# A change to a kernel

A Trainium2 kernel in raw Bass. Each change is traced through the code before it is run; then its result is given, and at the end why.

## The inputs

From the reference program:

~~~python
D_MODEL = 1024
BATCH = 1
SEQ = 256
DEPTH = 2
N_HEADS = 16
HEAD_DIM = D_MODEL // N_HEADS
D_FF = ((8 * D_MODEL // 3 + 127) // 128) * 128
CONV_WIDTH = 3
Q_BLOCK = 128
N_MIXERS = 2
N_MOD = 6
RMS_EPS = 1e-6
N_SB_LAYERS = (DEPTH + 1) // 2
N_FOX_LAYERS = DEPTH // 2
GRID_W = 64
CTX_LEN = 256
N_MIXERS_2 = 4
NORM_EPS = 1e-6
ROPE_THETA = 10000.0
HEAD_DIM_2 = 64
BLOCK = 128
NEG_INF = -1e30
DIFF_HEADS = D_MODEL // (2 * HEAD_DIM_2)
DIFF_V_DIM = 2 * HEAD_DIM_2
DIFF_QK_WIDTH = 2 * DIFF_HEADS * HEAD_DIM_2
DIFF_V_WIDTH = DIFF_HEADS * DIFF_V_DIM
SHORT_CONV_W = 3
WIN_Q_HEADS = D_MODEL // HEAD_DIM_2
WIN_KV_HEADS = 4
WIN_GROUP = WIN_Q_HEADS // WIN_KV_HEADS
WINDOW = 128
SPAN = BLOCK + 2 * WINDOW
CONF_CONV_W = 31
D_FF_2 = -(-(8 * D_MODEL) // (3 * 256)) * 256
_drawn_inputs = setup_inputs
def setup_inputs(seed=0):
    out = dict(first_inputs(seed))
    for name, value in second_inputs(seed + 1).items():
        if name != "x":
            out[name + "_2"] = value
    return out
def setup_inputs(seed=0):
    import zlib
    import numpy as np
    out = dict(_drawn_inputs(seed))
    spreads = {}
    factors = {'g_ffn_post': 2.685,
     'b_conv': 6.979,
     'norm2_2': 3.083,
     'diff_q_norm_2': 8.0,
     'diff_k_norm_2': 8.0,
     'diff_lam_q1_2': 64.0,
     'diff_lam_k1_2': 64.0,
     'diff_lam_q2_2': 8.0,
     'diff_lam_k2_2': 8.0,
     'diff_subln_2': 5.291}
    for name, (base, spread) in spreads.items():
        noise = np.random.default_rng([zlib.crc32(name.encode()), seed]).standard_normal(out[name].shape)
        drawn = base * np.exp(spread * noise) if base else spread * noise
        out[name] = jnp.asarray(drawn.astype(out[name].dtype))
    for name, factor in factors.items():
        out[name] = (out[name] * factor).astype(out[name].dtype)
    return out
~~~

## The kernel

This version passes the check below. Parts that the changes do not touch are left out, as marked.

~~~python
import numpy as np
from contextlib import ExitStack
import concourse.bass as bass
from concourse import mybir
D, S, FF, H, P = 1024, 256, 2816, 16, 128
KT, FT = D // P, FF // P
EPS = 1e-6
NRAW, NSPL = 4, 6
LAYERS = 4
LAM_INIT = 0.8 - 0.6 * float(np.exp(-0.3 * 0))
NEG = -1e30
SM = {}
# ... lines 13 to 29 left out
def _order():
    start = {}
    for l in range(LAYERS):
# ... lines 33 to 37 left out
                _chunk(f"qkv{l}", 8 + i, ("v", l, 2 * i), ("v", l, 2 * i + 1))
                if l == 0 and i < 3:
                    _chunk("qk0", i, ("qk", i))
            if l == 1:
                _chunk("wfg", 0, ("fg",))
            for j in range(1 - l, 4):
                _chunk(f"qkv{l}", j, ("q", l, j, 0), ("q", l, j, 1))
                _chunk(f"qkv{l}", 4 + j, ("k", l, j, 0), ("k", l, j, 1))
        elif l == 2:
            for g in range(6):
                half, kind = g // 3, g % 3
                for q in range(2):
                    _chunk("qkv2", 4 * kind + 2 * half + q, ("d", g, q, 0), ("d", g, q, 1))
        else:
            for j in range(4):
                for n, name in ((4, "c"), (8, "u"), (0, "b")):
                    _chunk("qkv3", n + j, (name, j, 0), (name, j, 1))
        for i in range(4):
            _chunk(f"wo{l}", i, ("wo", l, 2 * i), ("wo", l, 2 * i + 1))
        start["ffn", l] = len(HALF)
        for j in range(11):
            _chunk(f"gate{l}", j, ("gate", l, j, 0), ("gate", l, j, 1))
            _chunk(f"up{l}", j, ("up", l, j, 0), ("up", l, j, 1))
        for i in range(11):
            _chunk(f"down{l}", i, ("down", l, 2 * i), ("down", l, 2 * i + 1))
    start["mix", LAYERS] = len(HALF)
    return start
START = _order()
NH = len(HALF)
CHUNK_OF = {n: (c, n - halves[0]) for c, (_, _, halves) in enumerate(CHUNKS) for n in halves}
STEPS_FIRST = [(0, p, j) for q in range(4) for p in (1, 0) for j in (2 * q, 2 * q + 1)]
def rows_of(l, p):
    return [0] if l < 2 else [1, 2] if l == 2 and p < 2 else [1]
LO_AHEAD = {0: START["mix", 0] + 14, 1: START["mix", 1] + 15}
HEAD_STEPS = (17, H + 4)
HEADS_AFTER = {}
for _l in range(2):
    for _i in range(16):
        if _i >= 4:
            HEADS_AFTER[LO_AHEAD[_l] + _i] = [(_l, _i - 4)]
    HEADS_AFTER[LO_AHEAD[_l] + 15] += [(_l, s) for s in range(12, HEAD_STEPS[_l])]
UNITS = [2 if g % 3 == 0 else 4 for g in range(6)]
UNIT_LIST = [(g, t) for g in range(6) for t in range(UNITS[g])]
SLOTS = len(UNIT_LIST) + 10
for _u in range(SLOTS):
    _done = sum(1 for u in range(min(_u + 1, len(UNIT_LIST))) if UNIT_LIST[u][1] == UNITS[UNIT_LIST[u][0]] - 1)
# ... lines 84 to 91 stand in the diff
    def heads(l, first, last):
        return [("head", l, s) for s in range(first, last)]
    def halves(first, last):
        return [("lo", n) for n in range(first, last)]
    _spread([(0, 2), (0, 3)], [("head", 0, s + d) for s in range(0, 12, 2) for d in (0, 1, 1)])
# ... lines 97 to 109 stand in the diff
def _order_of_steps():
    steps = list(STEPS_FIRST)
    for n in range(NH):
        steps += MODS_AT.get(("lo", n), [])
        for place in HEADS_AFTER.get(n, []):
            steps += MODS_AT.get(("head", *place), [])
    return steps
STEP_AT, FIN_AT = {}, {}
def _mod_counts():
    for l, p, j in _order_of_steps():
        for c in rows_of(l, p):
            STEP_AT[l, p, j, c] = len(STEP_AT) + 1
            if (l, p) in ((0, 0), (0, 1)):
                if p == 0 and j % 2:
                    FIN_AT[0, 1, j // 2] = 3 * (j // 2) + 3
            elif j == 7:
                before = max(FIN_AT.values())
                FIN_AT[l, p, c] = before + (2 if p in (1, 4) or (p in (2, 5) and l < 2) else 1)
_mod_counts()
GATES = [(l, p) for l in range(LAYERS) for p in (2, 5)]
GATE_OUT, GATE_IN = {}, {}
def _gate_loads():
    for gate, after, then in (
            ((0, 2), ("wo", 0, 6), ("gate", 0, 0, 0)), ((0, 5), ("down", 0, 14), ("down", 0, 18)),
            ((1, 2), ("q", 1, 3, 0), ("k", 1, 3, 0)), ((1, 5), ("down", 1, 14), ("down", 1, 18)),
            ((2, 2), ("d", 4, 0, 0), ("d", 5, 0, 0)), ((2, 5), ("down", 2, 14), ("down", 2, 18)),
            ((3, 2), ("c", 2, 0), ("c", 3, 0)), ((3, 5), ("down", 3, 16), ("down", 3, 20))):
        GATE_OUT["w", CHUNK_OF[HALF[after]][0]] = gate
        GATE_IN["w", CHUNK_OF[HALF[then]][0]] = gate
_gate_loads()
START_LOADS = {("w", CHUNK_OF[HALF["v", 0, 2 * q - 2]][0]): [("mod", 0, 1, q), ("mod", 0, 0, q)] for q in (1, 2, 3)}
START_PLACE = {item: i for i, item in enumerate(sum(START_LOADS.values(), []))}
FETCHES = []
FETCH_OF = {}
def _fetches():
    def want(item):
        if item not in FETCH_OF and item not in START_PLACE:
            FETCH_OF[item] = len(FETCHES)
            FETCHES.append(item)
    want(("mod", 0, 1, 0))
    want(("mod", 0, 0, 0))
    for n in range(NH):
        want(("w", CHUNK_OF[n][0]))
        for place in [("lo", n)] + [("head", *p) for p in HEADS_AFTER.get(n, [])]:
            for l, p, j in MODS_AT.get(place, []):
                want(("mod", l, p, j // 2))
_fetches()
SUMS_OUT = ("w", CHUNK_OF[HALF["k", 1, 2, 0]][0])
SUMS_IN = {FETCHES[FETCH_OF[SUMS_OUT] + i]: i for i in range(4)}
def build(nc, A, out):
    f32, f32r = mybir.dt.float32, mybir.dt.float32r
    ALU, ACT, AX = mybir.AluOpType, mybir.ActivationFunctionType, mybir.AxisListType
    stack = ExitStack()
    with stack:
        def sb(name, shape, dt=f32):
            return stack.enter_context(nc.sbuf_tensor(name, shape, dt))
        def sem(name):
            return stack.enter_context(nc.semaphore(name))
        with nc.sbuf_tensor("begin", [P, 14336], f32) as begin:
            pass
        with nc.sbuf_tensor("att", [P, 10240], f32) as att, nc.sbuf_tensor("oHL", [P, 2, KT, S], f32r) as oHL:
            pass
        aHL = sb("aHL", [P, 2, FT, S], f32r)
        sb("fill", [P, 14336 - 2 * FT * S], f32)
        raw = sb("raw", [P, NRAW, 2048])
# ... lines 175 to 181 stand in the diff
        xn = sb("xn", [P, 2, D])
        prod = sb("prod", [P, D], mybir.dt.bfloat16)
        tmp = sb("tmp", [P, 7, 512])
        sm = sb("sm", [P, NSM])
        modc = sb("modc", [P, 26, 8])
        ident = sb("ident", [P, P])
        ones = sb("ones", [P, P])
        tri_neg = sb("tri_neg", [P, P])
        ones_neg = sb("ones_neg", [P, P])
        st = sb("st", [P, 256])
        rope = sb("rope", [P, 4, 2, 64])
        kgt = sb("kgt", [P, 64])
        lamc = sb("lamc", [P, 4])
        subln = sb("subln", [P, P])
        phalf = sb("phalf", [P, 1])
        epsc = sb("epsc", [P, 1])
        ncum = sb("ncum", [H, S])
        mat = stack.enter_context(nc.psum_tensor("mat", [P, 8, 512], f32))
        s_raw = [sem(f"s_raw{i}") for i in range(NRAW)]
        s_first, s_start = sem("s_first"), [sem(f"s_start{i}") for i in range(len(START_PLACE))]
        s_small, s_x, s_tab, s_subln, s_ctx, s_out = (sem(n) for n in (
            "s_small", "s_x", "s_tab", "s_subln", "s_ctx", "s_out"))
        s_cin = [sem(f"s_cin{i}") for i in range(3)]
        s_half, s_prod, s_tile, s_tr, s_trc, s_gate_row = (sem(n) for n in (
            "s_half", "s_prod", "s_tile", "s_tr", "s_trc", "s_gate_row"))
        s_mem, s_const, s_c, s_spare, s_xn1 = (sem(n) for n in ("s_mem", "s_const", "s_c", "s_spare", "s_xn1"))
        s_hi, s_lo, s_tma, s_tmd, s_hh, s_hl = (sem(n) for n in ("s_hi", "s_lo", "s_tma", "s_tmd", "s_hh", "s_hl"))
        s_sq, s_pow, s_pow0, s_row = (sem(n) for n in ("s_sq", "s_pow", "s_pow0", "s_row"))
        s_step, s_mod, s_take, s_gate_out, s_gate_in = (sem(n) for n in (
            "s_step", "s_mod", "s_take", "s_gate_out", "s_gate_in"))
        s_v, s_qk, s_o, s_oh, s_ol = (sem(n) for n in ("s_v", "s_qk", "s_o", "s_oh", "s_ol"))
        s_sc, s_cum, s_turn, s_val = (sem(n) for n in ("s_sc", "s_cum", "s_turn", "s_val"))
        s_log, s_exp, s_w = (sem(n) for n in ("s_log", "s_exp", "s_w"))
        s_min, s_sp, s_max, s_nrm = (sem(n) for n in ("s_min", "s_sp", "s_max", "s_nrm"))
        s_mk, s_sel = (sem(n) for n in ("s_mk", "s_sel"))
        s_cumb = [sem(f"s_cumb{i}") for i in range(4)]
        s_sums, s_bm = sem("s_sums"), sem("s_bm")
        s_fg, s_fga, s_tabs, s_lamv, s_lame = (sem(n) for n in ("s_fg", "s_fga", "s_tabs", "s_lamv", "s_lame"))
        s_dev, s_dsq, s_dred, s_drs, s_dn, s_ropp, s_ropv, s_qkt, s_qke = (sem(n) for n in (
            "s_dev", "s_dsq", "s_dred", "s_drs", "s_dn", "s_ropp", "s_ropv", "s_qkt", "s_qke"))
        s_csq, s_cpow, s_crow, s_ctm, s_ctd, s_ch, s_cl = (sem(n) for n in (
            "s_csq", "s_cpow", "s_crow", "s_ctm", "s_ctd", "s_ch", "s_cl"))
        s_dsc, s_dmax, s_dexp, s_comb, s_dturn, s_dw, s_dval = (sem(n) for n in (
            "s_dsc", "s_dmax", "s_dexp", "s_comb", "s_dturn", "s_dw", "s_dval"))
        s_xo, s_xsq, s_xpow, s_xnorm, s_feat = (sem(n) for n in ("s_xo", "s_xsq", "s_xpow", "s_xnorm", "s_feat"))
        s_pad, s_cev, s_pb, s_cv, s_cm = (sem(n) for n in ("s_pad", "s_cev", "s_pb", "s_cv", "s_cm"))
        s_gate, s_gconv, s_silu, s_mul, s_ah, s_al = (sem(n) for n in (
# ... lines 229 to 235 stand in the diff
        v01 = att[:, 4096:6144].rearrange("p (t d) -> p t d", t=2)
        kT2 = att[:, 2048:6144].rearrange("p (k t) -> p k t", k=8)
        v2 = att[:, 6144:10240].rearrange("p (t d) -> p t d", t=4)
        cx = begin[:, 11264:13312].rearrange("p (t d) -> p t d", t=2)
        zs = [att[:, 6144 + 384 * i:6144 + 384 * i + 384] for i in range(4)]
        ws = [att[:, 6144 + 384 * i:6144 + 384 * i + 384] for i in range(4, 10)]
        def forget_w(h):
            return ws[h % 3]
        def forget_mask(h):
            return ws[3 + h % 3]
        def forget_sums_of(four):
            if four < 2:
                return xn[:, four, :]
            return tmp[:, 4 * four - 8:4 * four - 6, :].rearrange("p a b -> p (a b)")
        def forget_sums(h):
            return forget_sums_of(h // 4)[:, 256 * (h % 4):256 * (h % 4) + 256]
        tab_rope, tab_qkg, tab_lam = xn[:, 0, 0:512], xn[:, 0, 512:768], xn[:, 0, 768:1024]
        tab_prod = xn[:, 1, 0:128]
        start_loads = [begin[:, 2048 * i:2048 * i + 2048] for i in (0, 1, 2, 4, 5, 6)]
        pads = att[:, 0:1032].rearrange("p (b i t) -> p b i t", b=2, i=2)
        one_row = ones[0:H, 0:1].to_broadcast([H, S])
        pe, act, dve, pool, sp = nc.tensor, nc.scalar, nc.vector, nc.gpsimd, nc.sync
        def bank(b):
            return mat[:, b, :]
        def two(v):
            return v.rearrange("p (a b) -> p a b", a=2)
        BY_TILE = (2, 4)
        PARTED = (1, 2, 3)
        PARTED_BANKS = (5, 0, 2)
        def parted_bank(j, up):
            return PARTED_BANKS[(2 * j + up) % 3]
        def parted_count(l, j):
            return 11 * (l - PARTED[0]) + j
        def high_part(b):
            return mat[:, b:b + 2, 0:256]
        def low_part(b):
            return mat[:, b:b + 2, 256:512]
        def row_bank(l, p):
            return bank(4) if l in PARTED and p == 5 else bank(6)
        CTX_BANK = (5, 7, 4, 6)
        MOD_ROW = [6 * (b // 2) + 3 * (b % 2) for b in range(8)]
        MOD_AT = [0] + [max(FIN_AT[b // 2, 3 * (b % 2) + i, rows_of(b // 2, 3 * (b % 2) + i)[0]] for i in range(2))
                        for b in range(1, 8)]
        CTX_ROW, CTX_AT = 24, max(FIN_AT[2, 0, 2], FIN_AT[2, 1, 2])
        def post_stat(b, t, c):
# ... lines 281 to 301 left out
        for b in range(9):
# ... lines 303 to 330 left out
            if b == 0:
                for kt in range(KT):
# ... lines 333 to 402 left out
        def sync_program():
            sp.dma_start(cB[:, 0, :], A["crow"][0:1, :].to_broadcast([P, D])).then_inc(s_cin[0], 16)
            for f, item in enumerate(FETCHES):
# ... lines 406 to 442 left out
                    sp.dma_start(sm[:, :], A["smalls"]).then_inc(s_small, 16)
                if item == ("w", CHUNK_OF[HALF["v", 0, KT - 1]][0]):
                    sp.wait_ge(s_tr, 2)
                    sp.dma_start(tab_rope, A["rope"]).then_inc(s_tab, 16)
                    sp.dma_start(tab_qkg, A["qkg"].to_broadcast([P, 256])).then_inc(s_tab, 16)
                    sp.dma_start(tab_lam, A["lam"].to_broadcast([P, 256])).then_inc(s_tab, 16)
                    sp.dma_start(subln[:, :], A["subln"].to_broadcast([P, P])).then_inc(s_subln, 16)
                if item == ("w", CHUNK_OF[HALF["q", 0, 2, 0]][0]):
                    for c in (1, 2):
                        sp.dma_start(cB[:, c, :], A["crow"][c:c + 1, :].to_broadcast([P, D])).then_inc(s_cin[c], 16)
                if item == SUMS_OUT:
                    sp.wait_ge(s_fg, 5)
                    sp.dma_start(A["sums"], ncum[:, :]).then_inc(s_sums, 16)
                    sp.wait_ge(s_sums, 16)
                if item in SUMS_IN:
                    four = SUMS_IN[item]
                    sp.dma_start(forget_sums_of(four), A["sums"].rearrange("(f h) t -> f (h t)", h=4)[four:four + 1, :]
                                 .to_broadcast([P, D])).then_inc(s_cumb[four], 16)
                if item == ("w", CHUNK_OF[HALF["gate", 1, 2, 0]][0]):
                    sp.wait_ge(s_half, HALF["wo", 1, KT - 1] + 1)
                    sp.dma_start(cx, A["ctx"].rearrange("o (t p) d -> p (o t) d", p=P)).then_inc(s_ctx, 16)
            sp.wait_ge(s_row, ROW[8, "c01"])
            sp.dma_start(out[0, 0:P, :], x[:, 0, :]).then_inc(s_out, 16)
            for c in range(2):
                sp.wait_ge(s_row, ROW[8, f"c1{c}"])
                sp.dma_start(out[0, P:2 * P, 512 * c:512 * c + 512], x[:, 1, 512 * c:512 * c + 512]).then_inc(s_out, 16)
            sp.wait_ge(s_out, 48)
        def split_weights(n):
            return whi[:, n % NSPL, :], wlo[:, n % NSPL, :]
        def gate_row(l, p):
            pe.wait_ge(s_mod, FIN_AT[l, p, rows_of(l, p)[0]])
            pe.transpose(row_bank(l, p)[0:8, 0:P], modc[:, 6 * l + p, :], ident[:, :]).then_inc(s_gate_row, 1)
        def boundary_product(first, b, ahead):
            for late in range(2):
                for i in range(2):
                    n = first + i
                    if late == 0:
                        pe.wait_ge(s_lo, n + 1)
                    wh, wl = (w.rearrange("p (k n) -> p k n", k=8) for w in split_weights(n))
                    o = bank(b)[:, 256 * i:256 * i + 256]
                    for k in range(4 * late, 4 * late + 4):
                        if i == 0 and k % 2 == 0:
                            pe.wait_ge(s_hl, max(HL[ahead, t, k // 2] for t in range(2)))
                        pe.matmul(o, wh[:, k, :], hH[:, k, :], start=(k == 0 and i == 0), stop=False)
                        pe.matmul(o, wh[:, k, :], hL[:, k, :], start=False, stop=False)
# ... lines 488 to 499 stand in the diff
                    n = first + i
                    if late == 0:
                        pe.wait_ge(s_lo, n + 1)
                    wh, wl = (w.rearrange("p (k n) -> p k n", k=8) for w in split_weights(n))
                    for k in range(4 * late, 4 * late + 4):
                        if i == 0 and k % 2 == 0:
                            pe.wait_ge(s_hl, max(HL[ahead, t, k // 2] for t in range(2)))
                        m = parted_step(bank(b + i), wh[:, k, :], wl[:, k, :], k)
                    if late:
                        m.then_inc(s_half, 1)
        def parted_product(first, b):
            for i in range(2):
                n = first + i
                pe.wait_ge(s_lo, n + 1)
                wh, wl = (w.rearrange("p (k n) -> p k n", k=8) for w in split_weights(n))
                for k in range(KT):
                    m = parted_step(bank(b + i), wh[:, k, :], wl[:, k, :], k)
                m.then_inc(s_half, 1)
        def feature_product(first, b, between=None, tiles=2):
            for i in range(tiles):
                n = first + i
                pe.wait_ge(s_lo, n + 1)
                wh, wl = (w.rearrange("p (k n) -> p k n", k=8) for w in split_weights(n))
                o = bank(b)[:, 256 * i:256 * i + 256]
                for k in range(KT):
                    pe.matmul(o, wh[:, k, :], hH[:, k, :], start=(k == 0), stop=False)
                    pe.matmul(o, wh[:, k, :], hL[:, k, :], start=False, stop=False)
                    m = pe.matmul(o, wl[:, k, :], hH[:, k, :], start=False, stop=(k == KT - 1))
                m.then_inc(s_half, 1)
                if i == 0 and between:
                    between()
        def token_order(nk, groups, split=2):
            k0 = 0
            for i, n in enumerate(groups):
                ks = range(k0, k0 + 2 * n)
                k0 += 2 * n
                if i == len(groups) - 1 and split:
                    for t in range(2):
                        yield from ((k, t, c) for c in range(2) for k in ks) if t < split else ((k, t) for k in ks)
                elif n == 1 and k0 < nk:
                    yield from ((k, t) for k in ks for t in range(2))
                else:
                    yield from ((k, t) for t in range(2) for k in ks)
        def token_product(*args, **kwargs):
            for _ in token_parts(*args, **kwargs):
                pass
        def token_parts(halves, nk, order, sH, sL, ready, then=None):
            for k, t, *half in order:
                n = halves[k]
# ... lines 549 to 553 left out
                wh, wl = split_weights(n)
                left, low = sH[:, k, P * t:P * t + P], sL[:, k, P * t:P * t + P]
                for c in chunks:
                    pe.matmul(bank(2 * t + c), left, wh[:, 512 * c:512 * c + 512], start=(k == 0), stop=False)
                for c in chunks:
                    pe.matmul(bank(2 * t + c), left, wl[:, 512 * c:512 * c + 512], start=False, stop=False)
                for c in chunks:
                    m = pe.matmul(bank(2 * t + c), low, wh[:, 512 * c:512 * c + 512], start=False,
# ... lines 562 to 569 left out
        def transposes(b, t, first, last, copy=0):
            for p in range(first, last + 1):
# ... lines 572 to 598 left out
        def tensor_program():
            pe.wait_ge(s_const, 1)
            for t in range(2):
# ... lines 602 to 605 left out
                for k in range(KT):
                    m = pe.transpose(start_tile(k)[:, P * t:P * t + P], xn[:, t, P * k:P * k + P], ident[:, :])
                m.then_inc(s_tr, 1)
            for l in range(LAYERS):
# ... lines 610 to 623 left out
                order = token_order(KT, [1, 1, 1, 1] if l == 2 else [1, 1, 2])
# ... lines 625 to 630 left out
                wo = token_parts(range(HALF["wo", l, 0], HALF["wo", l, 0] + KT), KT, order, oH, oL, o_ready)
# ... lines 632 to 640 left out
                for j in range(11):
                    if l in PARTED:
# ... lines 643 to 661 left out
                def a_ready(k, t):
# ... lines 663 to 666 left out
                    if k == 0 and l in PARTED:
# ... lines 668 to 674 left out
        def start_product(q):
# ... lines 676 to 679 left out
            wh, wl = (w.rearrange("p (k n) -> p k n", k=2) for w in split_weights(n))
            for i in range(2):
                k = 2 * q + i
                pe.wait_ge(s_hl, k + 1)
                for f in range(4):
                    o = bank((4, 7)[f // 2])[:, 256 * (f % 2):256 * (f % 2) + 256]
                    ws = slice(P * f, P * f + P)
                    pe.matmul(o, wh[:, i, ws], hH[:, k, :], start=(k == 0 and f % 2 == 0), stop=False)
                    pe.matmul(o, wh[:, i, ws], hL[:, k, :], start=False, stop=False)
                    m = pe.matmul(o, wl[:, i, ws], hH[:, k, :], start=False, stop=(k == KT - 1 and f % 2 == 1))
            m.then_inc(s_half, 1)
        def tensor_causal(l, wo):
# ... lines 692 to 699 left out
            v = token_parts([HALF["v", l, k] for k in range(KT)], KT, token_order(KT, [3, 1] if l else [1, 1, 1, 1], 0), hH, hL,
# ... lines 701 to 859 left out
        def tensor_unit(u):
            g, t = UNIT_LIST[u]
            tt, o = t % 2, bank(unit_bank(u))
            sH, sL = (hH, hL) if t < 2 else (oH, oL)
# ... lines 864 to 867 left out
            for i in range(4):
# ... lines 869 to 875 left out
                wh, wl = (w.rearrange("p (k n) -> p k n", k=2) for w in split_weights(n))
                for j in range(2):
                    k = 2 * i + j
                    left, low = sH[:, k, P * tt:P * tt + P], sL[:, k, P * tt:P * tt + P]
                    pe.matmul(o, left, wh[:, j, :], start=(k == 0), stop=False)
                    pe.matmul(o, left, wl[:, j, :], start=False, stop=False)
                    m = pe.matmul(o, low, wh[:, j, :], start=False, stop=(k == KT - 1))
# ... lines 883 to 973 left out
        def hi(count=1):
            for n in range(done_hi[0], min(done_hi[0] + count, NH)):
                c, h = CHUNK_OF[n]
                f = FETCH_OF["w", c]
                act.wait_ge(s_raw[f % NRAW], 16 * (f // NRAW + 1))
                if n >= NSPL:
                    act.wait_ge(s_half, n - NSPL + 1)
                act.activation(whi[:, n % NSPL, :], raw[:, f % NRAW, 1024 * h:1024 * h + 1024], ACT.Copy).then_inc(s_hi, 1)
            done_hi[0] = min(done_hi[0] + count, NH)
# ... lines 983 to 988 left out
        def scalar_pair(b, t, *pairs):
            for p in pairs:
# ... lines 991 to 994 left out
                for j in range(2):
                    kt, row = 2 * p + j, MOD_ROW[b]
                    y = hH[:, kt, P * t:P * t + P] if both else tmp[:, 2 * t + p // 2, 256 * (p % 2) + P * j:][:, 0:P]
# ... lines 998 to 1002 left out
        def scalar_high(b, t, *pairs):
            for p in pairs:
# ... lines 1005 to 1008 left out
                act.activation(hH[:, 2 * p:2 * p + 2, P * t:P * t + P], pair_tile(t, p), ACT.Copy).then_inc(s_hh, 1)
        def wait_product(engine, b, t, c):
            if t == 1 and (c == 1 or b in BY_TILE):
                engine.wait_ge(s_half, START["ffn", (b - 1) // 2] if b % 2 else START["mix", b // 2])
            else:
                engine.wait_ge(s_prod, PROD[b, t, c])
        def scalar_square(b, kind, t, c):
            whole = kind == "o" and b in BY_TILE and t == 1
            cs = slice(0, 1024) if whole else slice(512 * c, 512 * c + 512)
            if kind == "o":
                wait_product(act, b, t, c)
                src, y = (mat[:, 2:4, :], two(xn[:, 1, :])) if whole else (bank(2 * t + c), xn[:, t, cs])
# ... lines 1021 to 1036 left out
        def scalar_boundary(b, early=0):
            low = b <= 4
            if low:
                scalar_square(b, "o", 0, 0)
                hi(early)
                scalar_square(b, "o", 0, 1)
                hi(early)
# ... lines 1044 to 1063 left out
            hi(4)
        def scalar_by_tile(b):
            scalar_square(b, "o", 0, 0)
            scalar_square(b, "o", 0, 1)
            hi(1)
            scalar_square(b, "x", 0, 0)
            scalar_square(b, "x", 0, 1)
            hi(1)
# ... lines 1072 to 1075 left out
            if b == 2:
                hi(1)
            scalar_pair(b, 0, 2)
            scalar_high(b, 0, 2)
            if b == 2:
                scalar_square(b, "x", 1, 0)
                scalar_square(b, "x", 1, 1)
                hi(1)
            scalar_pair(b, 0, 3)
            scalar_high(b, 0, 3)
            if b == 4:
                scalar_square(b, "x", 1, 0)
                scalar_square(b, "x", 1, 1)
                hi(1)
# ... lines 1090 to 1093 left out
            if b == 4:
                hi(1)
        def start_rows(k):
            return tmp[:, k // 2, 256 * (k % 2):256 * (k % 2) + 256]
        def scalar_program():
# ... lines 1099 to 1105 left out
            hi(1)
            act.wait_ge(s_tr, 2)
            for q in range(4):
# ... lines 1109 to 1114 left out
                for k in (2 * q, 2 * q + 1):
                    act.wait_ge(s_tma, k + 1)
                    act.activation(hH[:, k, :], start_rows(k), ACT.Copy).then_inc(s_hh, 1)
                if q == 0:
                    hi(1)
                    act.activation(tmp[:, 3, :], bank(7), ACT.Copy).then_inc(s_spare, 1)
                if q < 3:
                    hi(3)
                    if q == 2:
                        hi(1)
            for l in range(LAYERS):
# ... lines 1126 to 1131 left out
                if l in (0, 3):
                    hi(2 if l == 0 else 4)
# ... lines 1134 to 1138 left out
                if l == 1:
                    hi(6)
# ... lines 1141 to 1146 left out
                    hi(12)
                else:
                    hi(18)
# ... lines 1150 to 1153 left out
        def scalar_causal(l):
            if l == 1:
                hi(6)
            else:
                hi(2)
                act.wait_ge(s_half, HALF["qk", 3] + 1)
                for n, dst in enumerate((qT, kT)):
                    act.activation(dst[:, 0:2, :], two(bank((4, 7)[n])), ACT.Copy, scale=(0.125 if n == 0 else 1.0)
                                   ).then_inc(s_qk, 1)
                hi(2)
            for t in range(2):
                if t == 0:
                    act.wait_ge(s_prod, PROD["v", l])
                else:
                    act.wait_ge(s_half, HALF["v", l, KT - 1] + 1)
                act.activation(two(v01[:, t, :]), mat[:, 2 * t:2 * t + 2, :], ACT.Copy).then_inc(s_v, 1)
                hi(1)
            if l == 0:
                act.preload_act_table_set("natural_log_exp_and_others")
            else:
                hi(1)
# ... lines 1175 to 1182 left out
            for j in range(1 - l, 4):
# ... lines 1184 to 1186 left out
                for n, dst in enumerate((qT, kT)):
                    hi(1)
# ... lines 1189 to 1191 left out
                    act.activation(dst[:, 2 * j:2 * j + 2, :], two(bank(4 if n == 0 else 7)), ACT.Copy,
                                   scale=(0.125 if n == 0 else 1.0)).then_inc(s_qk, 1)
                    hi(1)
# ... lines 1195 to 1199 left out
            while l == 1 and at < H + 4:
                step(at)
                if at >= 16:
                    hi(1)
# ... lines 1204 to 1265 left out
        def scalar_differential():
            for u in range(SLOTS):
                if u == 2:
                    gate_taken(2, 2)
                if 0 < u < len(UNIT_LIST) and ends_group(u - 1):
                    hi(2)
                if 0 < u <= len(UNIT_LIST):
                    scalar_unit(u - 1)
                if u == len(UNIT_LIST):
                    scalar_diff_out(0)
                    scalar_diff_out(1)
                    hi(2)
# ... lines 1278 to 1282 left out
                if ends_group(u):
                    hi(2)
# ... lines 1285 to 1290 left out
                if 25 <= u < 29:
                    hi(1)
# ... lines 1293 to 1342 left out
        def scalar_diff_out(i):
            act.wait_ge(s_feat, i + 1)
            act.activation(oH[:, 2 * i:2 * i + 2, :], two(bank(OUT_BANK[i])), ACT.Copy).then_inc(s_oh, 1)
# ... lines 1346 to 1352 left out
                    if m == 0 and n >= 3:
                        act.wait_ge(s_xsq, n - 2)
                    if m == 1 and n >= 1:
                        act.wait_ge(s_comb, 3 * (n - 1) + 3)
                    act.activation(second_map() if m else weights_tile(n), bank(4 + m), ACT.Exp,
                                   bias=diff_stat(n, m), accum_out=diff_stat(n, 2 + m)).then_inc(s_dexp, 1)
            n = step_at(position - 1)
            if n is not None:
                act.wait_ge(s_dturn, n + 1)
                act.activation(weights_tile(n), bank(6), ACT.Copy).then_inc(s_dw, 1)
            n = step_at(position - 2)
            if n is not None:
                act.wait_ge(s_dval, n + 1)
                act.activation(diff_out(n), bank(7)[:, 0:P], ACT.Identity, scale=diff_stat(n, 4)).then_inc(s_xo, 1)
                act.wait_ge(s_xo, n + 1)
                act.activation(weights_tile(n)[:, 0:P], diff_out(n), ACT.Square, accum_out=diff_stat(n, 7)).then_inc(s_xsq, 1)
                scalar_power(diff_stat(n, 7), 128, s_xsq, n + 1, s_xpow, 2 * n + 1)
        def scalar_short_conv():
            for j in range(4):
                hi(1)
                act.wait_ge(s_half, HALF["c", j, 1] + 1)
                if j >= 2:
                    act.wait_ge(s_pb, j - 1)
                act.activation(tmp[:, 4 + j % 2, :], bank((4, 7)[(3 * j) % 2]), ACT.Copy).then_inc(s_cev, 1)
                hi(4)
                act.wait_ge(s_cm, j + 1)
                act.activation(oH[:, 2 * j:2 * j + 2, :], two(tmp[:, j % 3, :]), ACT.Copy).then_inc(s_oh, 1)
                hi(1)
        def gate_low(j):
            return two(tmp[:, 3 + j % 2, :])
        def up_low(j):
            return two(tmp[:, 5 + j % 2, :])
        def scalar_parted(l, j):
            i, y = parted_count(l, j), tmp[:, j % 3, :]
            if i >= 2:
                act.wait_ge(s_gsum, i - 1)
            if l < 2 and j >= 2:
                act.wait_ge(s_gconv, 2 * (11 * l + j - 1))
            act.activation(gate_low(j), low_part(parted_bank(j, 0)), ACT.Copy).then_inc(s_glow, 1)
            hi(1)
            act.wait_ge(s_gsum, i + 1)
            if l < 2:
                if j >= 3:
                    act.wait_ge(s_al, 11 * l + j - 2)
                for n in range(2):
# ... lines 1398 to 1413 stand in the diff
                    act.wait_ge(s_cin[j - 2], 16)
                    act.activation(cB[:, j - 2, :], cB[:, j - 2, :], ACT.Silu).then_inc(s_c, 1)
                y, g = tmp[:, j % 3, :], bank(4)
                hi(1)
                act.wait_ge(s_half, HALF["gate", l, j, 1] + 1)
                if l in PARTED:
                    scalar_parted(l, j)
                    continue
                if j >= 3:
                    act.wait_ge(s_al, 11 * l + j - 2)
                for n in range(2):
                    bias, w2 = (sm[:, SM[name][0] + 2 * j + n:SM[name][0] + 2 * j + n + 1]
                                for name in (f"bc{l}", f"wc{l}2"))
                    m = act.activation(y[:, 256 * n:256 * n + 256], g[:, 256 * n:256 * n + 256], ACT.Identity, bias=bias,
                                       scale=w2)
                m.then_inc(s_gate, 1)
                hi(1)
                act.wait_ge(s_gconv, 2 * (11 * l + j) + 2)
                act.activation(y, y, ACT.Silu).then_inc(s_silu, 1)
                hi(1)
                act.wait_ge(s_mul, 11 * l + j + 1)
                act.activation(aH[:, 2 * j:2 * j + 2, :], two(y), ACT.Copy).then_inc(s_ah, 1)
                hi(1)
        done_lo = [0]
        def lo(count=1):
            for n in range(done_lo[0], min(done_lo[0] + count, NH)):
                c, h = CHUNK_OF[n]
                f = FETCH_OF["w", c]
                dve.wait_ge(s_hi, n + 1)
                dve.tensor_tensor(out=wlo[:, n % NSPL, :], in0=raw[:, f % NRAW, 1024 * h:1024 * h + 1024],
                                  in1=whi[:, n % NSPL, :].bitcast(f32), op=ALU.subtract).then_inc(s_lo, 1)
                for step in MODS_AT.get(("lo", n), []):
                    mod_step(*step)
            done_lo[0] = min(done_lo[0] + count, NH)
        def mod_step(l, p, j):
            item = ("mod", l, p, j // 2)
            if item in START_PLACE:
                tile = start_loads[START_PLACE[item]]
                dve.wait_ge(s_start[START_PLACE[item]], 16)
            else:
                f = FETCH_OF[item]
                tile = raw[:, f % NRAW, :]
                if f == 0 and j == 0:
                    dve.wait_ge(s_first, 16)
                else:
# ... lines 1459 to 1508 left out
        def vector_low(b, t, *pairs):
            for p in pairs:
# ... lines 1511 to 1514 left out
                dve.tensor_tensor(out=hL[at], in0=pair_tile(t, p), in1=hH[at].bitcast(f32), op=ALU.subtract
                                  ).then_inc(s_hl, 1)
        def vector_gated(b, t, c):
# ... lines 1518 to 1523 left out
            if b in BY_TILE and t == 1:
                m = dve.tensor_tensor(out=two(xn[:, 1, :]), in0=mat[:, 2:4, :], in1=two(gtb[:, g, :]), op=ALU.mult)
# ... lines 1526 to 1609 left out
        def vector_program():
# ... lines 1611 to 1616 left out
            for q in range(4):
# ... lines 1618 to 1626 left out
                for k in (2 * q, 2 * q + 1):
                    dve.wait_ge(s_hh, k + 1)
                    dve.tensor_tensor(out=hL[:, k, :], in0=start_rows(k), in1=hH[:, k, :].bitcast(f32), op=ALU.subtract
# ... lines 1630 to 1870 left out
        def vector_diff_out(i):
            dve.wait_ge(s_oh, 16 + i + 1)
            dve.tensor_tensor(out=oL[:, 2 * i:2 * i + 2, :], in0=two(bank(OUT_BANK[i])), in1=oH[:, 2 * i:2 * i + 2, :].bitcast(f32),
# ... lines 1874 to 1899 left out
        def vector_short_conv():
            dve.memset(att[:, 0:1032], 0.0).then_inc(s_pad, 1)
            dve.wait_ge(s_pad, 1)
            for j in range(4):
                pb, y = pads[:, j % 2], tmp[:, j % 3, :]
                yv = two(y)
# ... lines 1906 to 1909 left out
                dve.tensor_tensor(out=pb[:, :, 1:257], in0=two(bank((4, 7)[(3 * j + 1) % 2])), in1=two(tmp[:, 4 + j % 2, :]),
# ... lines 1911 to 1921 left out
                        m = dve.scalar_tensor_tensor(out=yv[:, n], in0=pb[:, n, at:at + 256], scalar=w[n][k], in1=yv[:, n],
                                                     op0=ALU.mult, op1=ALU.add)
                    m.then_inc(s_cv, 1)
                lo(1)
                dve.wait_ge(s_half, HALF["b", j, 1] + 1)
                dve.wait_ge(s_cv, 3 * j + 3)
                dve.tensor_tensor(out=y, in0=bank((4, 7)[(3 * j + 2) % 2]), in1=y, op=ALU.mult).then_inc(s_cm, 1)
                dve.wait_ge(s_oh, 20 + j + 1)
                dve.tensor_tensor(out=oL[:, 2 * j:2 * j + 2, :], in0=yv, in1=oH[:, 2 * j:2 * j + 2, :].bitcast(f32),
                                  op=ALU.subtract).then_inc(s_ol, 1)
                lo(1)
        def vector_ffn(l):
            for j in range(11):
                y, g = two(tmp[:, j % 3, :]), two(bank(4))
                lo(1)
                if l in PARTED:
                    i = parted_count(l, j)
                    dve.wait_ge(s_glow, i + 1)
                    if j >= 3 and l >= 2:
                        dve.wait_ge(s_al, 11 * l + j - 2)
                    dve.tensor_tensor(out=gate_low(j) if l < 2 else y, in0=high_part(parted_bank(j, 0)), in1=gate_low(j),
                                      op=ALU.add).then_inc(s_gsum, 1)
                    lo(1)
                if l < 2:
                    if l in PARTED:
                        g = gate_low(j)
                        dve.wait_ge(s_gsum, i + 1)
                    dve.wait_ge(s_gate, 11 * l + j + 1)
                    for back in (1, 0):
                        w = [sm[:, SM[f"wc{l}{back}"][0] + 2 * j + n:SM[f"wc{l}{back}"][0] + 2 * j + n + 1] for n in range(2)]
                        at = 2 - back
                        if back == 0:
                            dve.wait_ge(s_gconv, 2 * (11 * l + j) + 1)
                        for n in range(2):
                            m = dve.scalar_tensor_tensor(out=y[:, n, at:256], in0=g[:, n, 0:256 - at], scalar=w[n],
                                                         in1=y[:, n, at:256], op0=ALU.mult, op1=ALU.add)
                        m.then_inc(s_gconv, 1)
                lo(1 if l in PARTED else 2)
                if l in PARTED:
                    u = up_low(j)
                    dve.wait_ge(s_ulow, i + 1)
                    dve.tensor_tensor(out=u, in0=high_part(parted_bank(j, 1)), in1=u, op=ALU.add).then_inc(s_usum, 1)
                    dve.wait_ge(s_usum, i + 1)
                else:
                    dve.wait_ge(s_half, HALF["up", l, j, 1] + 1)
# ... lines 1967 to 1976 stand in the diff
            pool.wait_ge(sem_out, made - 1)
            pool.tensor_tensor(out=ss, in0=ss, in1=phalf[:, :], op=ALU.pow).then_inc(sem_out, 1)
        def pool_program():
            pool.wait_ge(s_mem, 1)
            pool.affine_select(out=ident[:, :], in_=ident[:, :], compare_op=ALU.not_equal, fill=1.0, base=0,
                               pattern=[[-1, P]], channel_multiplier=1).then_inc(s_const, 1)
            pool.affine_select(out=tri_neg[:, :], in_=ones_neg[:, :], compare_op=ALU.is_ge, fill=0.0, base=0,
                               pattern=[[-1, P]], channel_multiplier=1).then_inc(s_const, 1)
            for t in range(2):
                pool_power(norm_sum(0, t, 1), D, s_sq, t + 1, s_pow0, 2 * t + 2)
            for pair in range(6):
                pool_stick_masks(pair)
                pool_stick_weights(pair)
            pool_stick_masks(6)
            pool_stick_masks(7)
            pool_stick_weights(6)
            pool_stick_weights(7)
            for h in range(H):
                pool_forgetting(h)
        def stick_diagonal(h):
            return stick_w(h).rearrange("p (n t) -> p n t", n=3)[:, 0::2, :]
        def pool_stick_masks(pair):
            for h in (2 * pair, 2 * pair + 1):
                wd = stick_diagonal(h)
                pool.wait_ge(s_sp, h + 1)
                pool.affine_select(out=wd, in_=wd, compare_op=ALU.is_gt, fill=0.0, base=0, pattern=[[0, 2], [1, P]],
                                   channel_multiplier=-1).then_inc(s_mk, 1)
        def pool_stick_weights(pair):
            for h in (2 * pair, 2 * pair + 1):
                wd = stick_diagonal(h)
                pool.wait_ge(s_w, h + 1)
                pool.affine_select(out=wd, in_=wd, compare_op=ALU.is_gt, fill=0.0, base=0, pattern=[[0, 2], [1, P]],
                                   channel_multiplier=-1).then_inc(s_sel, 1)
        def pool_forgetting(h):
            y, w = forget_sums(h), forget_mask(h)
            pool.wait_ge(s_cumb[h // 4], 16)
            if h == 0:
                pool.wait_ge(s_v, 3)
            if h >= 3:
                pool.wait_ge(s_max, 2 * (h - 3) + 2)
            pool.affine_select(out=w[:, 0:128], in_=y[:, 0:128], compare_op=ALU.is_ge, fill=NEG, base=0, pattern=[[-1, P]],
                               channel_multiplier=1)
            pool.affine_select(out=w[:, 128:384], in_=y, compare_op=ALU.is_ge, fill=NEG, base=P, pattern=[[-1, S]],
                               channel_multiplier=1).then_inc(s_bm, 1)
        sync_program()
# ... lines 2022 to 2025 left out
def kernel(**inputs):
# ... lines 2027 to 2089 left out
    t = np.arange(S)
# ... lines 2091 to 2108 left out
    o = nc.dram_tensor("out_0_dram", (1, S, D), _mybir.dt.float32, kind="ExternalOutput").ap()
    A["gates"] = nc.dram_tensor("gates", (8, D), _mybir.dt.float32, kind="Internal").ap()
    A["sums"] = nc.dram_tensor("sums", (H, S), _mybir.dt.float32, kind="Internal").ap()
# ... lines 2112 to 2114 left out
~~~

## The check

Each version is built for the chip and then run in the instruction-level simulator with its race detector on. The run must end, and the outputs must be finite and agree with the reference within bounds. A version can fail by a data race, a semaphore race, a deadlock, NaN or inf, wrong values, a read of memory that it has not written, or a refusal by the build. The simulator fills memory that was never written with NaN and refuses most reads of bytes that still belong to an earlier tile.

## Change 1, to the kernel above

~~~diff
--- before.py
+++ after.py
@@ -84,8 +84,8 @@
     _late = min(max(_u - 24, 0), 4)
     HEADS_AFTER.setdefault(START["mix", 2] + 5 + 4 * _done + _late, []).append((2, _u))
 MODS_AT = {}
-def _spread(groups, places):
-    steps = [(l, p, j) for l, p in groups for j in range(8)]
+def _spread(groups, places, first=0, end=None):
+    steps = [(l, p, j) for l, p in groups for j in range(8)][first:end]
     for i, step in enumerate(steps):
         MODS_AT.setdefault(places[i * len(places) // len(steps)], []).append(step)
 def _plan():
@@ -97,13 +97,14 @@
     _spread([(0, 4)], heads(0, 13, 17))
     _spread([(0, 5), (1, 1), (1, 0)], halves(START["ffn", 0] + 4, START["ffn", 0] + 46))
     _spread([(1, 2), (1, 3)], halves(START["ffn", 0] + 46, START["ffn", 0] + 66))
-    _spread([(1, 4), (1, 5)], heads(1, 0, 16))
-    _spread([(2, 1)], halves(START["ffn", 1] + 8, START["ffn", 1] + 46))
+    _spread([(1, 4), (2, 1)], heads(1, 0, 10), 0, 12)
+    _spread([(1, 5)], heads(1, 10, 16))
+    _spread([(2, 1)], halves(START["ffn", 1] + 6, START["ffn", 1] + 42), 4)
     _spread([(2, 0), (2, 2)], halves(START["ffn", 1] + 46, START["ffn", 1] + 64))
     _spread([(2, 3)], heads(2, 6, 10))
     _spread([(2, 4)], heads(2, 16, 19))
-    _spread([(2, 5), (3, 1)], halves(START["ffn", 2] + 8, START["ffn", 2] + 40))
-    _spread([(3, 0), (3, 2), (3, 3)], halves(START["ffn", 2] + 40, START["ffn", 2] + 62))
+    _spread([(2, 5), (3, 1), (3, 0)], halves(START["ffn", 2] + 6, START["ffn", 2] + 44), 0, 20)
+    _spread([(3, 0), (3, 2), (3, 3)], halves(START["ffn", 2] + 44, START["ffn", 2] + 62), 4, 24)
     _spread([(3, 4)], halves(START["mix", 3] + 6, START["ffn", 3] - 4))
     _spread([(3, 5)], halves(START["ffn", 3] + 8, START["ffn", 3] + 44))
 _plan()
@@ -175,7 +176,7 @@
         whi = sb("whi", [P, NSPL, 1024], f32r)
         wlo = sb("wlo", [P, NSPL, 1024], f32r)
         x = sb("x", [P, 2, D])
-        hHL = sb("hHL", [P, 2, KT, S], f32r)
+        hHL = sb("hHL", [P, KT, 2, S], f32r)
         gtb = sb("gtb", [P, 2, D])
         grow = sb("grow", [8, P])
         cB = sb("cB", [P, 3, D])
@@ -229,7 +230,7 @@
             "s_gate", "s_gconv", "s_silu", "s_mul", "s_ah", "s_al"))
         s_glow, s_gsum, s_ulow, s_usum = (sem(n) for n in ("s_glow", "s_gsum", "s_ulow", "s_usum"))
         aH, aL = aHL[:, 0], aHL[:, 1]
-        hH, hL = hHL[:, 0], hHL[:, 1]
+        hH, hL = hHL[:, :, 0], hHL[:, :, 1]
         oH, oL = oHL[:, 0], oHL[:, 1]
         qT = att[:, 0:2048].rearrange("p (k t) -> p k t", k=8)
         kT = att[:, 2048:4096].rearrange("p (k t) -> p k t", k=8)
@@ -488,12 +489,14 @@
                         m = pe.matmul(o, wl[:, k, :], hH[:, k, :], start=False, stop=(k == KT - 1 and i == 1))
                     if late:
                         m.then_inc(s_half, 1)
+        def both_parts(k):
+            return hHL[:, k].rearrange("p a t -> p (a t)")
         def parted_step(o, wh, wl, k):
             if k == 0:
-                pe.matmul(two(o), wh, hHL[:, :, k, :], start=True, stop=False)
+                pe.matmul(o, wh, both_parts(k), start=True, stop=False)
                 return pe.matmul(o[:, 0:256], wl, hH[:, k, :], start=False, stop=False)
             pe.matmul(o[:, 0:256], wl, hH[:, k, :], start=False, stop=False)
-            return pe.matmul(two(o), wh, hHL[:, :, k, :], start=False, stop=(k == KT - 1))
+            return pe.matmul(o, wh, both_parts(k), start=False, stop=(k == KT - 1))
         def parted_boundary(first, b, ahead):
             for late in range(2):
                 for i in range(2):
@@ -1398,16 +1401,18 @@
                     bias, w2 = (sm[:, SM[name][0] + 2 * j + n:SM[name][0] + 2 * j + n + 1] for name in (f"bc{l}", f"wc{l}2"))
                     m = act.activation(y[:, 256 * n:256 * n + 256], gate_low(j)[:, n], ACT.Identity, bias=bias, scale=w2)
                 m.then_inc(s_gate, 1)
+                hi(1)
                 act.wait_ge(s_gconv, 2 * (11 * l + j) + 2)
             act.activation(y, y, ACT.Silu).then_inc(s_silu, 1)
-            hi(1)
+            if l >= 2:
+                hi(1)
             act.wait_ge(s_half, HALF["up", l, j, 1] + 1)
             if i >= 2:
                 act.wait_ge(s_mul, 11 * l + j - 1)
             act.activation(up_low(j), low_part(parted_bank(j, 1)), ACT.Copy).then_inc(s_ulow, 1)
+            hi(1)
             act.wait_ge(s_mul, 11 * l + j + 1)
             act.activation(aH[:, 2 * j:2 * j + 2, :], two(y), ACT.Copy).then_inc(s_ah, 1)
-            hi(1)
         def scalar_ffn(l):
             for j in range(11):
                 if l == 0 and 3 <= j < 5:
@@ -1967,10 +1972,13 @@
                     u = two(bank(7))
                 dve.wait_ge(s_silu, 11 * l + j + 1)
                 dve.tensor_tensor(out=y, in0=u, in1=y, op=ALU.mult).then_inc(s_mul, 1)
+                if l in PARTED:
+                    lo(1)
                 dve.wait_ge(s_ah, 11 * l + j + 1)
                 dve.tensor_tensor(out=aL[:, 2 * j:2 * j + 2, :], in0=y, in1=aH[:, 2 * j:2 * j + 2, :].bitcast(f32),
                                   op=ALU.subtract).then_inc(s_al, 1)
-                lo(1)
+                if l not in PARTED:
+                    lo(1)
         def pool_power(ss, n, sem_in, value, sem_out, made):
             pool.wait_ge(sem_in, value)
             pool.tensor_scalar(ss, ss, 1.0 / n, EPS, ALU.mult, ALU.add).then_inc(sem_out, 1)
~~~

### Trace

1. The diff, hunk by hunk.
 - `_spread` gains `first`/`end`, slicing the step list before it is spread over the places.
 - `_plan` moves modulation steps of (1,4), (1,5), (2,1), (2,5), (3,0), (3,1), (3,2). This touches `MODS_AT`, and through it `FETCHES`, `FETCH_OF`, the slots of `raw` (NRAW = 4), `STEP_AT` and `FIN_AT`.
 - `hHL` becomes `[P, KT, 2, S]`; `hH`, `hL` become `hHL[:, :, 0]` and `hHL[:, :, 1]`.
 - `parted_step` reads `both_parts(k)` as one 512-column moving operand into `o`.
 - `scalar_parted` moves two `hi(1)` calls (`s_raw`, `s_half`, `s_hi`, `whi`).
 - `vector_ffn` moves `lo(1)` ahead of the `s_ah` wait for layers in `PARTED` (`s_hi`, `s_lo`, `wlo`, `raw`).

2. Coverage of the steps. `[(1,4),(2,1)]` sliced 0:12 gives (1,4) j 0-7 and (2,1) j 0-3. `[(2,1)]` sliced from 4 gives j 4-7. `[(2,5),(3,1),(3,0)]` sliced 0:20 gives (3,0) j 0-3, and `[(3,0),(3,2),(3,3)]` sliced 4:24 gives (3,0) j 4-7 and the 16 others. Every step appears once. Both splits fall at j = 4, so no pair `j // 2` is divided between two spreads. `FIN_AT` is assigned at j = 7 in the new order and (2,1) still ends once. No step is lost.

3. Places of the sparse spread. `_spread([(2, 1)], halves(START["ffn", 1] + 6, START["ffn", 1] + 42), 4)` has 36 places and 4 steps. `places[i * len(places) // len(steps)]` gives offsets 0, 9, 18, 27. With F = START["ffn",1], step j = 4 stands after lo of F+6, j = 5 after F+15, j = 6 after F+24, j = 7 after F+33. Before the change there were 8 steps over 38 places: 0, 4, 9, 14, 19, 23, 28, 33, and the two steps of a pair were at most 5 halves apart. Now they are 9 apart.

4. Does a gap of 9 halves fit in a ring of four raw slots? `mod_step` takes `item = ("mod", l, p, j // 2)` and `tile = raw[:, f % NRAW, :]`. Steps 4 and 5 therefore read the same fetch, so the slot is in use until step 5 has run. `_fetches` walks n and wants the weight chunk of n, then the modulation items placed at n. Layer-1 FFN chunks hold two halves each: `_chunk(f"gate{l}", j, ("gate", l, j, 0), ("gate", l, j, 1))` and likewise for up. They start at F, so F+6 opens a chunk.
 - chunk (F+6, F+7): fetch f-1.
 - ("mod", 2, 1, 2): fetch f.
 - chunk (F+8, F+9): f+1.
 - chunk (F+10, F+11): f+2.
 - chunk (F+12, F+13): f+3.
 - chunk (F+14, F+15): f+4, the same slot as f, since (f+4) % 4 = f % 4.
 Are there other modulation items between that would alter the count? The (1,4), (1,5) and early (2,1) places are heads tied to `LO_AHEAD[1]` = START["mix",1] + 15 plus at most 15, that is up to mix+30. F lies 33 halves after mix 1 (v 8, fg 1, q and k 16, wo 8), so they end earlier. The (2,0)/(2,2) spread begins at F+46. Nothing falls between. Extra items could only bring the reuse sooner anyway.

5. Who waits on whom. `lo` does `dve.wait_ge(s_hi, n + 1)`, the subtract, and only then `for step in MODS_AT.get(("lo", n), [])`. Step (2,1,5) thus follows the subtracts for n = F+14 and F+15 on the vector queue. Those need `s_hi` at F+15 and F+16. `hi` for n = F+14 does `act.wait_ge(s_raw[f % NRAW], 16 * (f // NRAW + 1))` with the chunk's own fetch, f+4. That load overwrites the tile which step 5 still has to read.
 - If the load waits for the reader of f, the cycle is: load f+4 waits for step (2,1,5); the step waits for lo(F+15); lo waits for hi(F+14); hi waits for load f+4. No edge can give way.
 - If it did not wait for that reader, it would overwrite modulation data before it is read. The sync lines that make slot reuse wait (406 to 442) are left out. Slot reuse on the DMA queue must here be guarded by a semaphore, since the refill is issued by `sp` and the slot is read by `dve`, another engine. The `STEP_AT` counts and `s_step` exist as the counts for such a release, and the passing kernel reads modulation tiles from these slots throughout.
 The pair (6, 7), at F+24 and F+33, has the same form.

6. Do the other spreads have such a gap? 20 steps over 38 places are one or two halves apart; 20 over 18 are at most one apart. (1,5) over heads 10-15 uses heads 10, 10, 11, 12, 13, 13, 14, 15; (1,4)/(2,1) puts 12 steps over 10 heads. Those pairs lie close together. Only the four-step spread is stretched.

7. The new layout of `hHL`. `hHL[:, k]` is `[P, 2, 256]`, contiguous over 512 elements, and `"p a t -> p (a t)"` keeps high then low. The output `o` is one bank of 512 fp32, so columns 0-255 get the high product and 256-511 the low product, as `two(o)` gave. 512 moving columns are within the limit. `hH[:, k, :]` and `hH[:, 2*p:2*p+2, P*t:P*t+P]` keep their logical shapes over a larger stride. Size is unchanged: 2·8·256·4 = 16 KiB per partition. This closes.

8. Moved `hi` and `lo` calls. `scalar_parted` still makes the same number per j for both branches: one after `s_glow`, one at the gate or after the Silu, one after `s_ulow`, plus the one in `scalar_ffn`. The last now precedes `act.wait_ge(s_mul, ...)`, and its `s_half` wait reaches back six halves. With a full lead of six, half 4j+9 needs half 4j+3, and `HALF["up", l, j, 1]` has already been waited for. The vector side's `lo(1)` before `s_ah` needs an `s_hi` which scalar now issues before the `s_mul` wait, while `s_mul` is incremented before that `lo`. No cycle comes from these moves.

9. Weighing. The layout and call moves close. The sparse (2,1) spread keeps one of four raw slots occupied across nine halves, while the fifth fetch needed to reach its release is queued for that same slot. The stop comes in the layer-1 FFN around half F+14, on every schedule, given a slot release that waits for its reader. The forecast is a deadlock; a data race on `raw` would be the form only if the unseen refill wait ignored the second step.

Verdict before the run: it deadlocks (chance of passing: 4 in 100).

### Result

The version deadlocked.

~~~text
DeadlockException: Deadlock detected!
simulate(): machine quiescent with 7 timeline(s) still parked — deadlock:
  Core 0: SP waits for DVE, DVE waits for ACT, ACT waits for SP.
  Core 0: SP is stuck at I-325 (DMACopy, kernel.py:425): s_step (Sem141) is 106 and must be >= 108. DVE I-13159 (TensorScalarPtr, kernel.py:1473) would add 1, but comes 4 instructions after I-13152, where DVE is stuck; 101 more instructions would add to it.
  Core 0: DVE is stuck at I-13152 (TensorTensor, kernel.py:1448): s_hi (Sem131) is 145 and must be >= 146. ACT I-10119 (Activation, kernel.py:984) would add 1, but comes 1 instruction after I-10118, where ACT is stuck; 247 more instructions would add to it.
  Core 0: ACT is stuck at I-10118 (EventSemaphore, just before kernel.py:984): s_raw0 (Sem100) is 480 and must be >= 496. SP I-325 (DMACopy, kernel.py:425) would add 16, but SP is stuck at it; 42 more instructions would add to it.
  Core 0: PE is stuck at I-4157 (EventSemaphore, just before kernel.py:496): s_gsum (Sem215) is 2 and must be >= 3. DVE I-13154 (TensorTensor, kernel.py:1947) would add 1, but comes 1 instruction after I-13152, where DVE is stuck; 30 more instructions would add to it.
~~~

## Trying a fix

Step 5 of the trace found this cycle. With F = 131, DVE's `s_hi` >= 146 is half F+14; ACT's `s_raw0` >= 496 is fetch 120; SP's `s_step` >= 108 is step (2, 1, 5), 106 being (2, 1, 4). A repair must bring both steps of each fetched pair close together.

~~~diff
--- before.py
+++ after.py
@@ -100,5 +100,5 @@
     _spread([(1, 4), (2, 1)], heads(1, 0, 10), 0, 12)
     _spread([(1, 5)], heads(1, 10, 16))
-    _spread([(2, 1)], halves(START["ffn", 1] + 6, START["ffn", 1] + 42), 4)
+    _spread([(2, 1)], halves(START["ffn", 1] + 6, START["ffn", 1] + 8) + halves(START["ffn", 1] + 24, START["ffn", 1] + 26), 4)
     _spread([(2, 0), (2, 2)], halves(START["ffn", 1] + 46, START["ffn", 1] + 64))
     _spread([(2, 3)], heads(2, 6, 10))
~~~

Steps 4 and 5 now follow halves F+6 and F+7, steps 6 and 7 halves F+24 and F+25. Their slots are next needed by the chunks at F+14 and F+32, whose `hi` already needs `s_half` from products six halves earlier, hence later `lo` calls than the steps. Fetch order and counts follow from the plan. The risk is a second fault in the layer-2 spreads, the moved `hi` and `lo` calls, or the unseen body of `mod_step`. Chance of passing: 85 in 100.

The patched version passed the check.

The run confirms that the deadlock is gone; the patched version was not run on a chip. The patch cures the fault: steps 5 and 7 run eight halves earlier, while the fetch order and the waits stay the same. It gives up only the even spacing of these four steps. The try asked for more closeness than the rule does: the second step of a pair only has to stand ahead of the first `lo` that needs fetch f+4. The value F = 131 in the try rests partly on left-out lines 33 to 37. No run tested the other hunks alone.

## Why change 1 failed

The rule that decides the case is the code's: with `NRAW` = 4, the last reader of fetch f must come before its in-order queue waits for anything that needs fetch f+4. Before the change the pairs of (2,1) were 4 or 5 halves apart, so each second step stood ahead of the chunk that is fetch f+4. The same waits would form a cycle on a chip, which would hang; not run there.

The trace in hindsight. The forecast was right. Steps 3 to 5 decided it, and they hold. Step 5 rested on the left-out sync lines for the refill's wait; the message supplies that wait and so settles the alternative of an overwrite race on `raw`. The second pair that step 5 names, F+24 and F+33, has the same form but was not reached; the patched version has neither gap. The deadlock came before most later uses of the `hHL` layout and the moved `hi` and `lo` calls; the patched version keeps those edits and passes with them.

To carry over. When steps that share one ring fetch are spread out, count the fetches issued between the first and last reader: the last must run before any instruction on its own queue needs the fetch that reuses the slot, here f + `NRAW`.
